# A change to a kernel

A Trainium2 kernel in raw Bass. Each change is traced through the code before it is run; then its result is given, and at the end why.

## The inputs

From the reference program:

~~~python
D_MODEL = 1024
BATCH = 1
SEQ = 256
DEPTH = 2
GRID_W = 64
CTX_LEN = 256
N_MIXERS = 2
GLA_HEADS = 4
GLA_DK = D_MODEL // 2
GLA_DV = D_MODEL
GLA_DK_HEAD = GLA_DK // GLA_HEADS
GLA_DV_HEAD = GLA_DV // GLA_HEADS
GLA_LOW_RANK = 16
GLA_GATE_NORM = 16.0
GLA_CHUNK = 64
ROPE_BASE = 10000.0
NA_HEADS = 16
NA_HEAD_DIM = D_MODEL // NA_HEADS
NA_KH = 8
NA_KW = 16
D_FF = 2816
CONV_W = 3
EPS = 1e-6
DEPTH_2 = 1
N_META = 16
D_MIX = D_MODEL
D_HYENA = D_MIX // 2
D_HGRN = D_MIX - D_HYENA
HYENA_ORDER = 2
SHORT_CONV = 3
FILTER_EMB = 33
FILTER_BANDS = (FILTER_EMB - 1) // 2
FILTER_HIDDEN = 64
DECAY_TARGET = 1e-2
FAST_DECAY_PCT = 0.3
SLOW_DECAY_PCT = 1.5
HGRN_HEAD_DIM = 128
HGRN_HEADS = D_HGRN // HGRN_HEAD_DIM
CHUNK = 64
N_GROUPS = 8
EXPERTS_PER_GROUP = 8
N_EXPERTS = N_GROUPS * EXPERTS_PER_GROUP
TOP_K = 2
D_EXPERT = D_MODEL // 2
MOE_BLOCK = 128
D_HYENA_PROJ = (HYENA_ORDER + 1) * D_HYENA
D_HGRN_PROJ = 5 * D_HGRN
D_IN_PROJ = D_HYENA_PROJ + D_HGRN_PROJ
def setup_inputs(seed=0):
    out = dict(first_inputs(seed))
    for name, value in second_inputs(seed + 1).items():
        if name != "x":
            out[name + "_2"] = value
    return out
def setup_inputs(seed=0):
    import zlib
    import numpy as np
    out = dict(_drawn_inputs(seed))
    spreads = {}
    factors = {'norm1_g': 3.395,
     'norm2_g': 3.411,
     'ffn_conv_b': 3.646,
     'gla_a_b': 3.18,
     'gla_norm_g': 5.121,
     'na_rpb': 7.567,
     'conv_b_2': 2.674,
     'filt_freq_2': 6.135,
     'hyena_norm_2': 5.34,
     'lb_fwd_2': 8.0,
     'lb_bwd_2': 8.0,
     'hgrn_norm_2': 6.954,
     'norm_mix_2': 3.166,
     'norm_ffn_2': 4.088,
     'norm_final_2': 5.642}
    for name, (base, spread) in spreads.items():
        noise = np.random.default_rng([zlib.crc32(name.encode()), seed]).standard_normal(out[name].shape)
        drawn = base * np.exp(spread * noise) if base else spread * noise
        out[name] = __import__('jax').numpy.asarray(drawn.astype(out[name].dtype))
    for name, factor in factors.items():
        out[name] = (out[name] * factor).astype(out[name].dtype)
    return out
~~~

## The kernel

This version passes the check below. Parts that the changes do not touch are left out, as marked.

~~~python
from contextlib import ExitStack
import numpy as np
import concourse.bass as bass
from concourse import mybir
F32 = mybir.dt.float32
I32 = mybir.dt.int32
U32 = mybir.dt.uint32
ALU = mybir.AluOpType
ACT = mybir.ActivationFunctionType
AX_X = mybir.AxisListType.X
P = 128
D = 1024
DC = D // P
NT = 256
TT = 512
# ... lines 16 to 19 left out
GRID = 64
NA_H, NA_KH, NA_KW = 16, 8, 16
N_META = 16
T2 = N_META + NT
NFFT = 2 * T2
NF = T2 + 1
HY = 512
HC = HY // P
# ... lines 28 to 34 stand in the diff
GATE_NORM = 16.0
FT = [(0, 128), (128, 128), (256, NF - 256)]
TTILE = [(0, 128), (128, 128), (256, T2 - 256)]
STILE = [(s, min(128, SLOTS - s)) for s in range(0, SLOTS, 128)]
# ... lines 39 to 50 left out
KR = {"desc": (0, 8), "valid": (8, 3), "eio": (11, 64), "iota": (75, SLOTS)}
KR_N = 75 + SLOTS
def first_block_slabs(d):
    def cols(w, c0, n):
        return w[:, c0:c0 + n].rearrange("(c p) n -> p c n", p=P)
# ... lines 56 to 65 left out
    def wide(w, names):
        for s, free in enumerate(names):
# ... lines 68 to 79 left out
def build(nc, d, out):
    ctx = ExitStack()
    with ctx:
        def sb(name, shape, dt=F32):
            return ctx.enter_context(nc.sbuf_tensor("s_" + name, shape, dt))
        class Sems(dict):
            def __missing__(self, name):
                self[name] = ctx.enter_context(nc.semaphore(name))
# ... lines 88 to 94 stand in the diff
        sq = sb("sq", [P, 2, TT])
        rstd = sb("rstd", [P, TT])
        cols = sb("cols", [P, NCOL])
        ka = sb("ka", [P, KA_N])
# ... lines 99 to 104 left out
        AW = (nc.sbuf_bytes_remaining // 4 if not callable(nc.sbuf_bytes_remaining) else nc.sbuf_bytes_remaining() // 4) - 64
        arena = sb("arena", [P, AW])
        def carve(start=0, tensor=None, limit=None):
            at = [start]
            flat = arena if tensor is None else tensor
            def take(*shape):
                n = int(np.prod(shape))
                v = flat[:, at[0]:at[0] + n]
                at[0] += n
                assert at[0] <= (limit or AW), (at[0], AW)
                if len(shape) == 2:
                    v = v.rearrange("p (a b) -> p a b", b=shape[1])
                if len(shape) == 3:
                    v = v.rearrange("p (a b c) -> p a b c", b=shape[1], c=shape[2])
                return v
            take.at = at
            return take
        def col(name, i, n=1, rows=P):
            o = COL[name][0] + i
            return cols[0:rows, o:o + n]
        ident = ka[:, 0:128]
# ... lines 126 to 130 left out
        g_qk, g_v, g_S = t(8, TT), t(4, D), t(2, 8, 256)
# ... lines 132 to 137 left out
        t = carve()
        f_act, f_t1 = t(FC, TT), t(4, TT)
        t = carve()
        n_q, n_k, n_v, n_o = t(DC, NT), t(DC, TT), t(4, D), t(DC, NT)
# ... lines 142 to 149 left out
        t = carve()
# ... lines 151 to 156 left out
        t = carve(b2_at)
        spec = t(2, 6, HY)
        spec_at = t.at[0]
        win, fw3, f_hs, f_hd = t(3, 2, HY), t(4, HY), t(3, HY), t(3, HY)
        f_h, f_z, f_w12, f_k = t(T2), t(T2), t(2, HID), t(T2)
# ... lines 162 to 174 stand in the diff
        r_sel = t(T2)
        t3 = carve(DC * T2, tensor=xflat, limit=DC * TT)
        kr, wr = t3(KR_N), t3(DC, NG + NE)
        r_lg, r_t1, r_t2 = t(3, NG + NE), t(3, NE), t(3, NE)
# ... lines 179 to 188 stand in the diff
        for n, (parts, kc, w, f) in enumerate(slabs):
            s = n % NRING
            count[s] = count.get(s, 0) + 16 * len(parts)
            place.append(slot(s)[:, 0:kc * w].rearrange("p (c n) -> p c n", n=w))
# ... lines 193 to 195 left out
        FIRST = {}
        n = 0
        for name, k in (("ada", 24), ("gla", 6), ("gla_out", 2), ("ffn0", 11), ("ffn0_out", 8), ("na", 6), ("na_out", 2),
                        ("ffn1", 11), ("ffn1_out", 8), ("in2", 8), ("out2", 2)):
# ... lines 200 to 207 stand in the diff
        e_in = [f"expert_in{i}" for i in range(6)]
        sems = S
        block = ctx.enter_context(nc.Block())
        class G:
            T, DV, m0, nc_, tail, scale, base = TT, 256, 0, 8, None, 1.0 / GATE_NORM, 0
# ... lines 213 to 225 left out
        class H:
            T, DV, m0, nc_, tail, scale, base = T2, 128, N_META, 4, (0, N_META), 1.0, 8
# ... lines 228 to 244 left out
        seen = [0, 0]
# ... lines 246 to 260 left out
        def _(sp):
            for n, (parts, kc, w, f) in enumerate(slabs):
                if free[n]:
                    sp.wait_ge(S[free[n][0]], free[n][1])
                for o, wd, view in parts:
                    sp.dma_start(place[n][:, :, o:o + wd], view).then_inc(S[landed[n][0]], 16)
            def expert_slab(e, b, part, wait):
                s, k = eslot(b, part)
                dst = slot(s)
                src = [d["w_gate_2"], d["w_up_2"], d["w_down_2"]][part]
# ... lines 271 to 277 left out
                sp.dma_start(dv, v).then_inc(S[e_in[s]], 16)
            def before_load(b, part):
                s, k = eslot(b, part)
                if k == 0:
                    if s < NRING:
                        last = max(i for i in range(len(slabs)) if i % NRING == s)
                        return lambda: sp.wait_ge(S[slabs[last][3][0]], slabs[last][3][1])
                    return lambda: sp.wait_ge(S["hyena_done"], 1)
                return None
            def used(b, part):
                i = 0 if (b, part) == (0, 0) else 1 if (b, part) == (0, 1) else (3 * b - 1 + part if part < 2 else 3 * b + 4)
                j = i - 6
                if j == 0 or j == 1:
                    return ("gu_mm", 1)
                bb, rr = divmod(j - 2, 3)
                return ("gu_mm", bb + 2) if rr < 2 else ("down_mm", bb + 1)
            def load(e, b, part):
                w = before_load(b, part)
                if w is None:
                    name, val = used(b, part)
                    w = lambda: sp.wait_ge(S[name], val)
                expert_slab(e, b, part, w)
            load(0, 0, 0)
            load(0, 0, 1)
            for b in range(2):
                load(b + 1, b + 1, 0)
                load(b + 1, b + 1, 1)
                load(b, b, 2)
            LOOPS = (NE - 4) // 2
            with sp.Fori(0, LOOPS) as i:
                for j in range(2):
                    b = 2 + j
                    for e0, part in ((b + 1, 0), (b + 1, 1), (b, 2)):
# ... lines 311 to 324 stand in the diff
            for i, n in enumerate((1024, 256, 128, 512)):
                pool.memset(ones[:, i, :], 1.0 / n).then_inc(S["ones_set"], 1)
            pool.memset(one1[:, :], 1.0).then_inc(S["ones_set"], 1)
            pool.memset(eps[:, :], EPS).then_inc(S["ones_set"], 1)
            pool.wait_ge(S["ffn_out_x"], 2 * DC)
            pool.memset(n_bias[:, :, :], 0.0).then_inc(S["zeroed"], 1)
            pool.wait_ge(S["zeroed"], 1)
# ... lines 332 to 339 left out
            for i, (t0, n) in enumerate(TTILE):
# ... lines 341 to 345 left out
            for i, (t0, n) in enumerate(TTILE):
# ... lines 347 to 349 left out
            pool.dma_start(f_w12[0:EMB, 0, :], d["filt_w1_2"]).then_inc(S["filt_in"], 16)
            pool.dma_start(f_w12[0:HID, 1, :], d["filt_w2_2"]).then_inc(S["filt_in"], 16)
            pool.wait_ge(S["proj_x"], 4 * DC)
            pool.dma_start(kr, d["k_route"]).then_inc(S["route_in"], 16)
            pool.dma_start(wr, d["w_route"].rearrange("(c p) n -> p c n", p=P)).then_inc(S["route_in"], 16)
            pool.memset(xg[:, :, SLOTS:SLOTS + WIN], 0.0).then_inc(S["zeroed"], 1)
            pool.memset(r_lg, 0.0).then_inc(S["zeroed"], 1)
        @block.tensor
        def _(pe):
            mm = pe.matmul
            def got(n):
                pe.wait_ge(S[landed[n][0]], landed[n][1])
                return place[n]
            def norm_sum(name, chunks, bank, T, n):
                q0, i = norms[name]
                for c in range(chunks):
                    pe.wait_ge(S["sq_ready"], q0 + c + 1)
                    mm(pb[bank][:, 0:T], ON[n], sq[:, (q0 + c) % 2, 0:T], start=c == 0, stop=c == chunks - 1)\
                        .then_inc(S["sq_used"], 1)
            def ffn(l, T):
                n0 = FIRST[f"ffn{l}"]
                pe.wait_ge(S["mod_h"], DC * (2 * l + 2))
                for j in range(FC // 2):
                    w = got(n0 + j)
                    for u in range(4):
# ... lines 375 to 381 left out
                        for c in range(DC):
                            last = mm(pb[i % 8][:, 0:T], w[:, c, o:o + 128], hT[:, c, 0:T], start=c == 0, stop=c == DC - 1)
# ... lines 384 to 424 left out
            def rope_turn(u):
# ... lines 426 to 428 left out
                mm(pb[4 + u % 2][:, 0:NT], kg[:, 0:128], g_qk[:, u, 0:NT], start=True, stop=True).then_inc(S["rope_mm"], 1)
# ... lines 430 to 620 left out
            mm(pb[0][0:HID, 0:T2], f_w12[0:EMB, 0, :], f_z[0:EMB, :], start=True, stop=True).then_inc(S["filt_mm"], 1)
            pe.wait_ge(S["filt_sin"], 1)
            mm(pb[1][0:HID, 0:T2], f_w12[0:HID, 1, :], f_h[0:HID, :], start=True, stop=True).then_inc(S["filt_mm"], 1)
            pe.wait_ge(S["filt_sin"], 2)
            pe.wait_ge(S["dft_in"], 9 * 16)
            for od in range(2):
# ... lines 627 to 634 left out
                for i in range(6):
                    f0, m = FT[i % 3]
                    src = f_hs if i < 3 else f_hd
# ... lines 638 to 677 left out
            for i, (t0, n) in enumerate(TTILE):
                for hf in range(2):
                    for c in range(4):
                        last = pe.transpose(pb[2 * i + hf][0:n, 128 * c:128 * c + 128], h2T[:, 4 * hf + c, t0:t0 + n], ident)
                    last.then_inc(S["h2_tr"], 1)
            pe.wait_ge(S["route_in"], 32)
            for i, (t0, n) in enumerate(TTILE):
                for c in range(DC):
                    last = mm(pb[7][0:n, 72 * i:72 * i + 72], h2T[:, c, t0:t0 + n], wr[:, c, :], start=c == 0, stop=c == DC - 1)
# ... lines 687 to 689 left out
            for i in range(3):
                for j in range(i + 1):
                    last = mm(pb[6][:, 64 * i:64 * i + 64], striu if j == i else one1[:, :], r_M[:, 2, j, :], start=j == 0, stop=j == i)
            for j in range(3):
                last = mm(pb[6][:, 192:256], one1[:, :], r_M[:, 2, j, :], start=j == 0, stop=j == 2)
            last.then_inc(S["pos_mm"], 1)
            pe.wait_ge(S["route_S"], 1)
            for c in range(DC):
                for hf in range(2):
                    g = 2 * c + hf
                    if g >= 4:
                        pe.wait_ge(S["xg_ev"], g - 3)
                    for k, (t0, n) in enumerate(TTILE):
                        last = mm(pb[g % 4][:, 0:T2], r_h2[0:n, k, 128 * c:128 * c + 128], r_S[0:n, k, T2 * hf:T2 * hf + T2], start=k == 0, stop=k == 2)
                    last.then_inc(S["xg_mm"], 1)
            pe.wait_ge(S["route_S"], 2)
            for s, (s0, m) in enumerate(STILE):
                if s >= 2:
                    pe.wait_ge(S["sgt_ev"], s - 1)
                for k, (t0, n) in enumerate(TTILE):
                    last = pe.transpose(pb[4 + s % 2][0:m, t0:t0 + n], r_Sg[0:n, k, s0:s0 + m], ident[0:n, 0:n])
# ... lines 711 to 763 stand in the diff
                for s, (s0, n) in enumerate(STILE):
                    last = mm(pb[m % 4][:, 0:T2], y_s[0:n, s, 128 * m:128 * m + 128], r_SgT[0:n, s, :], start=s == 0, stop=s == len(STILE) - 1)
                last.then_inc(S["comb_mm"], 1)
            pe.wait_ge(S["moe_x"], DC)
            norm_sum("nfin", DC, 7, T2, 1024)
        @block.scalar
        def _(act):
            A = act.activation
# ... lines 772 to 779 left out
            A(sc[:, :], col("c2", 0, 2 * DC), ACT.Silu).then_inc(S["sc_ready"], 1)
            def copies(n, mmsem, evsem, bank, dst, func=ACT.Copy, scale=None, ahead=0):
                for u in range(n):
# ... lines 783 to 785 left out
                    A(o, b, func, **({} if scale is None else {"scale": scale(u)})).then_inc(S[evsem], 1)
            def squares(name, chunks, src):
                q0, _ = norms[name]
                for c in range(chunks):
                    if q0 + c >= 2:
                        act.wait_ge(S["sq_used"], q0 + c - 1)
                    s = src(c)
                    A(sq[:, (q0 + c) % 2, 0:s.shape[1]], s, ACT.Square).then_inc(S["sq_ready"], 1)
            def sqrt(name, chunks, bank, T):
# ... lines 795 to 799 left out
                A(rstd[:, 0:T], pb[bank][:, 0:T], ACT.Sqrt, bias=eps[:, 0:1]).then_inc(S["rs_sqrt"], 1)
# ... lines 801 to 807 left out
            def ffn(l, T):
                for i in range(FC):
# ... lines 810 to 816 left out
                    A(f_t1[:, i % 4, 0:T], f_t1[:, i % 4, 0:T], ACT.Silu).then_inc(S["ffn_silu"], 1)
            for g in range(24):
# ... lines 819 to 821 left out
                A(ada_row[:, g % 2, :], pb[g % 2][0:2, :], ACT.Copy).then_inc(S["ada_row"], 1)
# ... lines 823 to 830 left out
            def gate_log(hd):
# ... lines 832 to 835 left out
                A(g_e2, pb[0][:, :], ACT.Abs, bias=col("gab", HEADS * dr + h)).then_inc(S["gl_abs"], 1)
                act.wait_ge(S["gl_abs"], hd + 1)
                A(g_e2, g_e2, ACT.Exp, scale=-1.0).then_inc(S["gl_exp"], 1)
                act.wait_ge(S["gl_exp"], hd + 1)
                A(g_e2, g_e2, ACT.Ln, bias=one1[:, 0:1]).then_inc(S["gl_ln"], 1)
            def decays(cf, hd):
# ... lines 842 to 846 left out
                A(cf.e2, cf.tg, ACT.Exp, scale=-cf.scale).then_inc(S["decay"], 1)
                A(cf.tg, cf.tg, ACT.Exp, scale=cf.scale).then_inc(S["decay"], 1)
                a, b = cf.m0, cf.m0 + cf.nc_ * CH
                A(cf.dk[:, a:b], cf.dm[:, a:b], ACT.Exp, scale=-cf.scale).then_inc(S["decay"], 1)
                A(cf.dm[:, a:b], cf.dm[:, a:b], ACT.Exp, scale=cf.scale).then_inc(S["decay"], 1)
                if hd >= 2:
                    act.wait_ge(S["o_mm"], n // 2)
                A(cf.e3[:, dr, :], cf.tb, ACT.Exp, scale=cf.scale).then_inc(S["decay"], 1)
                A(cf.tm, cf.tm, ACT.Exp, scale=cf.scale).then_inc(S["decay"], 1)
# ... lines 856 to 859 left out
                A(cf.e5[:, dr, 0:cf.nc_], v[:, :, CH - 1 if dr == 0 else 0], ACT.Exp, scale=cf.scale).then_inc(S["decay"], 1)
# ... lines 861 to 868 left out
            def scan_read(cf, h):
                no = h if cf is G else HEADS + h
                act.wait_ge(S["o_mm"], no + 1)
                for e in range(cf.DV // 128):
                    A(cf.o(h, e), pb[6 + e][:, 0:cf.T], ACT.Copy).then_inc(S["o_ev"], 1)
                act.wait_ge(S["o_ev"], 2 * h + 2 if cf is G else 8 + h + 1)
            gate_log(0)
            for hd in range(8):
# ... lines 877 to 883 left out
                A(g_sr[:, hd % 2, :], pb[1][:, :], ACT.Silu).then_inc(S["gla_r_ev"], 1)
# ... lines 885 to 900 left out
            def na_exp(i):
                act.wait_ge(S["na_max"], i + 1)
                A(n_s[:, i % 3, :], n_s[:, i % 3, :], ACT.Exp, bias=n_mx[:, i % 3, 1:2], accum_out=n_rs[:, i % 3, 0:1]).then_inc(S["na_exp"], 1)
            na_exp(0)
            for i in range(2 * NA_H):
# ... lines 906 to 911 left out
                A(n_pt[:, i % 2, :], pb[2 + i % 2][:, :], ACT.Copy).then_inc(S["na_pt"], 1)
                act.wait_ge(S["na_o_mm"], i + 1)
                p0 = 64 * (h % 2)
                A(n_o[p0:p0 + 64, h // 2, 128 * qt:128 * qt + 128], pb[4 + i % 2][p0:p0 + 64, 0:128], ACT.Copy).then_inc(S["na_o_ev"], 1)
# ... lines 916 to 927 left out
            for u in range(12):
                act.wait_ge(S["hy_mm"], u + 1)
                A(hy_u[:, u, :], pb[u % 4][:, 0:T2], ACT.Identity, bias=col("cb2", u), scale=col("cw2", 12 + u)).then_inc(S["hy_mid"], 1)
            copies(4, "hg_mm", "hg_ev", lambda u: pb[u % 4][:, 0:T2], lambda u: q_q[:, u, :], func=ACT.Silu)
            act.wait_ge(S["lb_diff"], 1)
            A(lbv[:, 0:8], lbv[:, 0:8], ACT.Exp).then_inc(S["lb_exp"], 1)
# ... lines 934 to 937 left out
            for u in range(8):
                A(q_lf[:, u, :], q_lf[:, u, :], ACT.Ln).then_inc(S["hg_lf"], 1)
# ... lines 940 to 946 left out
            for i in range(2):
                act.wait_ge(S["filt_arg"], i + 1)
                A(f_h[0:HID, :], f_k[0:HID, :], ACT.Sin).then_inc(S["filt_sin"], 1)
            for g in range(12):
# ... lines 951 to 953 left out
                A(spec[0:m, od, i, :], pb[4 + g % 2][0:m, :], ACT.Copy).then_inc(S["spec_ev"], 1)
            for od in range(2):
                for i, (t0, n) in enumerate(TTILE):
# ... lines 957 to 961 left out
                    A(u_tok[0:n, i, :], pb[i][0:n, :], ACT.Copy).then_inc(S["u_cp"], 1)
# ... lines 963 to 968 left out
            for i, (t0, n) in enumerate(TTILE):
                for hf in range(2):
                    act.wait_ge(S["h2_tr"], 2 * i + hf + 1)
                    A(r_h2[0:n, i, 512 * hf:512 * hf + 512], pb[2 * i + hf][0:n, :], ACT.Copy).then_inc(S["h2_cp"], 1)
            act.wait_ge(S["r_diff"], 1)
            A(r_oh[:, 4, :], r_oh[:, 4, :], ACT.Exp).then_inc(S["r_exp"], 1)
            act.wait_ge(S["r_diff"], 2)
            A(r_oh[:, 5, :], r_oh[:, 5, :], ACT.Exp).then_inc(S["r_exp"], 1)
            for c in range(DC):
                for hf in range(2):
                    g = 2 * c + hf
                    act.wait_ge(S["xg_mm"], g + 1)
                    A(xg[:, c, T2 * hf:T2 * hf + T2], pb[g % 4][:, 0:T2], ACT.Copy).then_inc(S["xg_ev"], 1)
            for s, (s0, m) in enumerate(STILE):
                act.wait_ge(S["sgt_tr"], s + 1)
# ... lines 984 to 1022 stand in the diff
            squares("nfin", DC, lambda c: zT[:, c, :])
            sqrt("nfin", DC, 7, T2)
            act.wait_ge(S["nfin_h"], DC)
# ... lines 1026 to 1028 left out
        def _(dve):
            steps = [0]
            def step(ins):
                steps[0] += 1
                ins.then_inc(S["dve_step"], 1)
                dve.wait_ge(S["dve_step"], steps[0])
            TTn, STT, TS = dve.tensor_tensor, dve.scalar_tensor_tensor, dve.tensor_scalar
# ... lines 1036 to 1039 left out
            def norm_mod(name, k, T):
# ... lines 1041 to 1044 left out
                dve.sem_inc(S["norm_done"], 1)
            def norm_plain(name, T, chunks, dst, src, gain, done):
                rsq(name, T)
                for c in range(chunks):
                    STT(out=dst(c), in0=src(c), scalar=gain(c), in1=rstd[:, 0:T], op0=ALU.mult, op1=ALU.mult).then_inc(S[done], 1)
                dve.wait_ge(S[done], chunks)
                dve.sem_inc(S["norm_done"], 1)
            def residual(m, mmsem, done, bank, T, l, part, ahead=0):
# ... lines 1053 to 1100 left out
            def gate_min(hd):
# ... lines 1102 to 1105 left out
                TS(g_tm, pb[0][:, :], col("gab", HEADS * dr + h), 0.0, ALU.add, ALU.min).then_inc(S["gl_min"], 1)
# ... lines 1107 to 1142 left out
            def decayed(cf, hd):
# ... lines 1144 to 1147 left out
                for i, (b, x) in enumerate(((cf.e2, k), (cf.tg, q), (cf.dk[:, a:z], k[:, a:z]), (cf.dm[:, a:z], q[:, a:z]),
                                            (cf.e3[:, dr, :], q), (cf.tm, k))):
                    dve.wait_ge(S["decay"], 7 * n + i + 1)
                    if i in (2, 3):
                        STT(out=b, in0=b, scalar=1.0, in1=x, op0=ALU.min, op1=ALU.mult).then_inc(S["decayed"], 1)
                    else:
                        TTn(b, b, x, ALU.mult).then_inc(S["decayed"], 1)
            def mask_scores(cf, hd):
# ... lines 1156 to 1168 left out
                dve.sem_inc(S["att_cp"], 1)
# ... lines 1170 to 1183 left out
            def gated(cf, h, name, base):
# ... lines 1185 to 1192 left out
                dve.sem_inc(S["norm_done"], 1)
# ... lines 1194 to 1208 left out
            def na_add(i):
# ... lines 1210 to 1216 left out
                TS(n_mx[:, i % 3, 1:2], n_mx[:, i % 3, 0:1], -1.0, None, ALU.mult).then_inc(S["na_max"], 1)
            na_add(0)
            for i in range(2 * NA_H):
# ... lines 1220 to 1223 left out
                TS(n_s[:, i % 3, :], n_s[:, i % 3, :], n_rs[:, i % 3, 1:2], None, ALU.mult).then_inc(S["na_p"], 1)
# ... lines 1225 to 1237 left out
            dve.sem_inc(S["lb_diff"], 1)
# ... lines 1239 to 1242 left out
            for u in range(8):
                dve.wait_ge(S["hg_ev"], 4 + u + 1)
                step(TS(q_lf[:, u, :], q_lf[:, u, :], lbv[:, 8 + u:9 + u], lbv[:, u:u + 1], ALU.mult, ALU.add))
                TS(q_k[:, u, :], q_lf[:, u, :], -1.0, 1.0, ALU.mult, ALU.add).then_inc(S["hg_k"], 1)
# ... lines 1247 to 1263 left out
            for i in range(2):
# ... lines 1265 to 1271 left out
                TS(k, k, 3.1415925, -3.1415925, ALU.min, ALU.max).then_inc(S["filt_arg"], 1)
# ... lines 1273 to 1311 left out
            dve.sem_inc(S["hyena_done"], 1)
# ... lines 1313 to 1317 left out
            dve.wait_ge(S["zeroed"], 3)
# ... lines 1319 to 1337 left out
            dve.sem_inc(S["r_diff"], 1)
# ... lines 1339 to 1348 left out
            dve.sem_inc(S["r_diff"], 1)
# ... lines 1350 to 1354 left out
            step(STT(out=oh[5], in0=oh[1], scalar=-2.0, in1=oh[5], op0=ALU.mult, op1=ALU.add))
# ... lines 1356 to 1368 left out
            cnt, incl, start = r_cnt[:, 0, :], r_cnt[:, 1, :], r_cnt[:, 2, :]
            step(dve.tensor_copy(cnt, pb[6][:, 192:256]))
            step(dve.tensor_tensor_scan(incl, one1[:, 0:NE], cnt, 0.0, ALU.mult, ALU.add))
            step(TTn(start, incl, cnt, ALU.subtract))
            step(TTn(r_t2, pb[6][:, 0:192].rearrange("p (t e) -> p t e", e=NE), start.unsqueeze(1).to_broadcast([P, 3, NE]), ALU.add))
            iota = kr[:, 75:75 + SLOTS]
            for k in range(2):
                step(TTn(r_t1, r_t2, r_M[:, k, :, :], ALU.mult))
                step(dve.tensor_reduce(sm[15 + k], r_t1, AX_X, ALU.add))
                step(TTn(sm[15 + k], sm[15 + k], valid, ALU.add))
                step(TS(sm[15 + k], sm[15 + k], -1.0, None, ALU.add))
            for i in range(3):
                step(TS(r_Sg[:, i, :], iota, sm[15][:, i:i + 1], None, ALU.is_equal))
                step(STT(out=r_S[:, i, :], in0=iota, scalar=sm[16][:, i:i + 1], in1=r_Sg[:, i, :], op0=ALU.is_equal, op1=ALU.add))
# ... lines 1383 to 1392 stand in the diff
                step(TTn(w_, exn, ex, ALU.add))
                step(TS(w_, w_, float(j), None, ALU.is_gt))
                step(STT(out=w_, in0=exn, scalar=float(j), in1=w_, op0=ALU.is_le, op1=ALU.mult))
                step(TS(a, exn, float(-WIN), float(WIN * (j + 1)), ALU.mult, ALU.add))
                step(TS(b, c0, float(-WIN), None, ALU.add))
# ... lines 1398 to 1411 stand in the diff
                step(TS(r_Sg[:, i, :], iota, sm[15][:, i:i + 1], sm[13][:, i:i + 1], ALU.is_equal, ALU.mult))
                for hf in range(2):
                    o = T2 * hf
                    step(TS(r_sel, iota[:, o:o + T2], sm[16][:, i:i + 1], sm[14][:, i:i + 1], ALU.is_equal, ALU.mult))
                    step(TTn(r_Sg[:, i, o:o + T2], r_Sg[:, i, o:o + T2], r_sel, ALU.add))
            dve.sem_inc(S["route_S"], 1)
# ... lines 1418 to 1459 stand in the diff
            dve.wait_ge(S["moe_x"], DC)
            norm_plain("nfin", T2, DC, lambda c: h2T[:, c, :], lambda c: zT[:, c, :], lambda c: col("nfin", c), "nfin_h")
def channel_columns(i):
# ... lines 1463 to 1471 left out
def bias_windows(rpb):
    rows = NT // GRID
    out = np.full((NA_H, rows, GRID, rows, GRID), -1e30, np.float32)
    for r in range(rows):
        for k in range(rows):
# ... lines 1477 to 1483 left out
    same = j[:, None] // (CH // 2) == j[None, :] // (CH // 2)
# ... lines 1485 to 1547 left out
~~~

## The check

Each version is built for the chip and then run in the instruction-level simulator with its race detector on. The run must end, and the outputs must be finite and agree with the reference within bounds. A version can fail by a data race, a semaphore race, a deadlock, NaN or inf, wrong values, a read of memory that it has not written, or a refusal by the build. The simulator fills memory that was never written with NaN and refuses most reads of bytes that still belong to an earlier tile.

## Change 1, to the kernel above

~~~diff
--- before.py
+++ after.py
@@ -28,7 +28,7 @@
 EMB, HID = 33, 64
 NE, NG, EPG = 64, 8, 8
 DE = 512
-WIN = 128
+WIN = 64
 SLOTS = 2 * T2
 EXTRA = SLOTS // WIN
 EPS = 1e-6
@@ -88,7 +88,7 @@
                 return self[name]
         S = Sems()
         pb = [ctx.enter_context(nc.psum_tensor(f"bank{i}", [P, 512], F32)) for i in range(8)]
-        NRING = 5
+        NRING = 4
         ring = sb("ring", [P, NRING, 4096])
         xT = sb("xT", [P, DC, TT])
         hT = sb("hT", [P, DC, TT])
@@ -162,13 +162,14 @@
         f_b = sq[:, 0, :]
         t = carve(spec_at)
         u_tok, yf, hy_tmp = t(3, HY), t(6, HY), t(2, HY)
-        slot5 = AW - 4096
-        t = carve(limit=slot5)
+        NB = NE + EXTRA
+        tail = AW - 2 * 4096
+        t = carve(limit=tail)
         r_at = t.at[0]
         r_h2, r_S, r_Sg = t(3, D), t(3, SLOTS), t(3, SLOTS)
-        t2 = carve(r_at, limit=slot5)
+        t2 = carve(r_at, limit=tail)
         e_xw, e_sg, e_hid = t2(2, DC, WIN), t2(2, DE), t2(2, DE)
-        e_hT, e_y = t2(2, 4, WIN), t2(2, D)
+        e_hT, e_y = t2(2, 4, WIN), t2(2, D // 2)
         t.at[0] = max(t.at[0], t2.at[0])
         r_SgT, xg_at = t(5, T2), t.at[0]
         xg = t(DC, SLOTS + WIN)
@@ -179,10 +180,10 @@
         r_sm = t(40, 3)
         r_oh = t(6, 24)
         r_M = t(3, 3, NE)
-        r_cnt, r_row, r_ti = t(6, NE), t(2, NE), t(2 * 72)
-        y_s = carve(xg_at, limit=slot5)(5, D)
+        r_cnt, r_row, r_ti = t(6, NE), t(2, NE), t(2 * NB + 1)
+        y_s = carve(xg_at, limit=tail)(5, D)
         def slot(n):
-            return ring[:, n, :] if n < NRING else arena[:, slot5:slot5 + 4096]
+            return ring[:, n, :] if n < NRING else arena[:, tail + 4096 * (n - NRING):tail + 4096 * (n - NRING + 1)]
         ysort = nc.dram_tensor("ysort", (SLOTS + 2 * WIN, D), F32, kind="Internal").ap()
         slabs = first_block_slabs(d)
         place, landed, free, owner, count = [], [], [], {}, {}
@@ -200,8 +201,6 @@
             FIRST[name] = n
             n += k
         assert n == len(slabs)
-        NB = NE + EXTRA
-        e_slot0 = len(slabs) % NRING
         def eslot(b, part):
             i = 3 * b + part if (b == 0 and part < 2) else (3 * b - 1 + part if part < 2 else 3 * b + 4)
             return i % 6, i // 6
@@ -311,14 +310,20 @@
                         name, val = used(e0, part)
                         expert_slab(2 * i + e0, e0, part,
                                     lambda: sp.wait_ge(S[name], 2 * i + val))
-            for b in range(2 + 2 * LOOPS, NB):
+            for b in range(2 + 2 * LOOPS, NE):
                 for bb, part in ((b + 1, 0), (b + 1, 1), (b, 2)):
-                    if bb >= NB:
-                        continue
-                    if bb == NE and part == 0:
-                        sp.wait_ge(S["tables"], 1)
-                    e = bb if bb < NE else sp.value_load(r_ti.bitcast(I32)[0:1, 72 + bb:73 + bb], min_val=0, max_val=NE - 1)
-                    load(e, bb, part)
+                    if bb < NE:
+                        load(bb, bb, part)
+            sp.wait_ge(S["tables"], 1)
+            table = r_ti.bitcast(I32)
+            n_extra = sp.value_load(table[0:1, 2 * NB:2 * NB + 1], min_val=0, max_val=EXTRA)
+            with sp.Fori(0, EXTRA) as j:
+                with sp.If(j < n_extra):
+                    e = sp.value_load(table[0:1, bass.ds(j + NB + NE, 1)], min_val=0, max_val=NE - 1)
+                    sp.wait_ge(S["extra_free"], j + 1)
+                    for part, src in enumerate((d["w_gate_2"], d["w_up_2"], d["w_down_2"])):
+                        v = src[bass.ds(e, 1), :, :].rearrange("o (c p) n -> p (o c) n", p=P)
+                        sp.dma_start(slot(part).rearrange("p (c n) -> p c n", n=src.shape[2]), v).then_inc(S["extra_in"], 16)
         @block.gpsimd
         def _(pool):
             pool.dma_start(xT[:, :, :], d["xT"].rearrange("(c p) t -> p c t", p=P)).then_inc(S["x_in"], 16)
@@ -711,53 +716,71 @@
                 last.then_inc(S["sgt_tr"], 1)
             pe.wait_ge(S["xg_ev"], 16)
             pe.wait_ge(S["sgt_ev"], 5)
+            pe.wait_ge(S["zeroed"], 4)
             def arrived(b, part, k):
                 s, k0 = eslot(b, part)
                 pe.wait_ge(S[e_in[s]], 16 * k + 16 * (k0 + 1))
                 return slot(s)
-            def gate_up(b, j, k, i=0):
+            def gate_up(j, w):
+                for c in range(DC):
+                    for part in range(2):
+                        last = mm(pb[j][64 * part:64 * part + 64, :], e_xw[:, j, c, :], w[part][:, c, :], start=c == 0, stop=c == DC - 1,
+                                  skip_group_check=True)
+                last.then_inc(S["gu_mm"], 1)
+            def turn(j):
+                for c in range(4):
+                    last = pe.transpose(pb[4][:, 128 * c:128 * c + 128], e_hid[:, j, 128 * c:128 * c + 128], ident)
+                last.then_inc(S["hid_tr"], 1)
+            def down(j, w):
+                for c in range(4):
+                    for hf in range(2):
+                        last = mm(pb[5 + j][64 * hf:64 * hf + 64, :], e_hT[:, j, c, :], w[:, c, 512 * hf:512 * hf + 512], start=c == 0, stop=c == 3,
+                                  skip_group_check=True)
+                last.then_inc(S["down_mm"], 1)
+            def gate_up_pass(b, j, k, i=0):
                 pe.wait_ge(S["xw"], i + b + 1)
-                for part in range(2):
-                    w = arrived(b, part, k).rearrange("p (c n) -> p c n", n=DE)
-                    if b >= 2:
-                        pe.wait_ge(S["hid"], i + b - 1)
-                    for c in range(DC):
-                        last = mm(pb[2 * j + part][:, :], e_xw[:, j, c, :], w[:, c, :], start=c == 0, stop=c == DC - 1)
-                last.then_inc(S["gu_mm"], 1)
-            def turn(b, j, i=0):
+                w = [arrived(b, part, k).rearrange("p (c n) -> p c n", n=DE) for part in range(2)]
+                if b >= 2:
+                    pe.wait_ge(S["hid"], i + b - 1)
+                gate_up(j, w)
+            def turn_pass(b, j, i=0):
                 pe.wait_ge(S["hid"], i + b + 1)
                 if b >= 1:
                     pe.wait_ge(S["hT_cp"], i + b)
-                for c in range(4):
-                    last = pe.transpose(pb[4][:, 128 * c:128 * c + 128], e_hid[:, j, 128 * c:128 * c + 128], ident)
-                last.then_inc(S["hid_tr"], 1)
-            def down(b, j, k, i=0):
+                turn(j)
+            def down_pass(b, j, k, i=0):
                 w = arrived(b, 2, k).rearrange("p (c n) -> p c n", n=D)
                 pe.wait_ge(S["hT_cp"], i + b + 1)
-                if b >= 1:
-                    pe.wait_ge(S["y_cp"], i + b)
-                for hf in range(2):
-                    for c in range(4):
-                        last = mm(pb[5 + hf][:, :], e_hT[:, j, c, :], w[:, c, 512 * hf:512 * hf + 512], start=c == 0, stop=c == 3)
-                last.then_inc(S["down_mm"], 1)
-            gate_up(0, 0, 0)
+                if b >= 2:
+                    pe.wait_ge(S["y_cp"], i + b - 1)
+                down(j, w)
+            gate_up_pass(0, 0, 0)
             for b in range(2):
-                turn(b, b % 2)
-                gate_up(b + 1, (b + 1) % 2, 0)
-                down(b, b % 2, 0)
+                turn_pass(b, b % 2)
+                gate_up_pass(b + 1, (b + 1) % 2, 0)
+                down_pass(b, b % 2, 0)
             LOOPS = (NE - 4) // 2
             with pe.Fori(0, LOOPS) as i:
                 for b in (2, 3):
-                    turn(b, b % 2, 2 * i)
-                    gate_up(b + 1, (b + 1) % 2, i, 2 * i)
-                    down(b, b % 2, i, 2 * i)
-            for b in range(2 + 2 * LOOPS, NB):
-                turn(b, b % 2)
-                if b + 1 < NB:
-                    gate_up(b + 1, (b + 1) % 2, 0)
-                down(b, b % 2, 0)
+                    turn_pass(b, b % 2, 2 * i)
+                    gate_up_pass(b + 1, (b + 1) % 2, i, 2 * i)
+                    down_pass(b, b % 2, i, 2 * i)
+            for b in range(2 + 2 * LOOPS, NE):
+                turn_pass(b, b % 2)
+                if b + 1 < NE:
+                    gate_up_pass(b + 1, (b + 1) % 2, 0)
+                down_pass(b, b % 2, 0)
+            n_extra = pe.value_load(r_ti.bitcast(I32)[0:1, 2 * NB:2 * NB + 1], min_val=0, max_val=EXTRA)
+            with pe.Fori(0, EXTRA) as j:
+                with pe.If(j < n_extra):
+                    pe.wait_ge(S["extra_in"], 48 * j + 48)
+                    pe.wait_ge(S["xw"], j + NE + 1)
+                    gate_up(0, [slot(part).rearrange("p (c n) -> p c n", n=DE) for part in range(2)])
+                    pe.wait_ge(S["hid"], j + NE + 1)
+                    turn(0)
+                    pe.wait_ge(S["hT_cp"], j + NE + 1)
+                    down(0, slot(2).rearrange("p (c n) -> p c n", n=D))
             pe.wait_ge(S["ys_in"], 5 * 16)
-            pe.wait_ge(S["y_cp"], NB)
             for m in range(DC):
                 if m >= 4:
                     pe.wait_ge(S["moe_x"], m - 3)
@@ -984,39 +1007,59 @@
                 A(r_SgT[0:m, s, :], pb[4 + s % 2][0:m, 0:T2], ACT.Copy).then_inc(S["sgt_ev"], 1)
             act.wait_ge(S["tables"], 1)
             rows = r_ti.bitcast(I32)
-            def silu(b, j, i=0):
+            def silu(j):
+                A(e_sg[0:64, j, :], pb[j][0:64, :], ACT.Silu).then_inc(S["silu"], 1)
+            def turned(j):
+                A(e_hT[:, j, :, :], pb[4][:, :].rearrange("p (a b) -> p a b", a=4)[:, :, 0:WIN], ACT.Copy).then_inc(S["hT_cp"], 1)
+            def y_rows(j, row):
+                for hf in range(2):
+                    act.dma_start(ysort[bass.ds(row, WIN), 512 * hf:512 * hf + 512], e_y[64 * hf:64 * hf + 64, j, :]).then_inc(S["y_out"], 16)
+            def silu_pass(b, j, i=0):
                 act.wait_ge(S["gu_mm"], i + b + 1)
                 if b >= 2:
                     act.wait_ge(S["hid"], i + b - 1)
-                A(e_sg[:, j, :], pb[2 * j][:, :], ACT.Silu).then_inc(S["silu"], 1)
-            def turned(b, j, i=0):
+                silu(j)
+            def turned_pass(b, j, i=0):
                 act.wait_ge(S["hid_tr"], i + b + 1)
                 if b >= 2:
                     act.wait_ge(S["down_mm"], i + b - 1)
-                A(e_hT[:, j, :, :].rearrange("p a b -> p (a b)"), pb[4][:, :], ACT.Copy).then_inc(S["hT_cp"], 1)
-            def y_out(b, j, i=0):
+                turned(j)
+            def y_pass(b, j, i=0):
                 row = act.value_load(rows[0:1, bass.ds(i + b, 1)], min_val=0, max_val=SLOTS)
                 act.wait_ge(S["y_cp"], i + b + 1)
                 if b >= 1:
-                    act.wait_ge(S["y_out"], 16 * i + 16 * b)
-                act.dma_start(ysort[bass.ds(row, WIN), :], e_y[:, j, :]).then_inc(S["y_out"], 16)
-            silu(0, 0)
+                    act.wait_ge(S["y_out"], 32 * i + 32 * b)
+                y_rows(j, row)
+            silu_pass(0, 0)
             for b in range(2):
-                turned(b, b % 2)
-                silu(b + 1, (b + 1) % 2)
-                y_out(b, b % 2)
+                turned_pass(b, b % 2)
+                silu_pass(b + 1, (b + 1) % 2)
+                y_pass(b, b % 2)
             LOOPS = (NE - 4) // 2
             with act.Fori(0, LOOPS) as i:
                 for b in (2, 3):
-                    turned(b, b % 2, 2 * i)
-                    silu(b + 1, (b + 1) % 2, 2 * i)
-                    y_out(b, b % 2, 2 * i)
-            for b in range(2 + 2 * LOOPS, NB):
-                turned(b, b % 2)
-                if b + 1 < NB:
-                    silu(b + 1, (b + 1) % 2)
-                y_out(b, b % 2)
-            act.wait_ge(S["y_out"], 16 * NB)
+                    turned_pass(b, b % 2, 2 * i)
+                    silu_pass(b + 1, (b + 1) % 2, 2 * i)
+                    y_pass(b, b % 2, 2 * i)
+            for b in range(2 + 2 * LOOPS, NE):
+                turned_pass(b, b % 2)
+                if b + 1 < NE:
+                    silu_pass(b + 1, (b + 1) % 2)
+                y_pass(b, b % 2)
+            act.wait_ge(S["y_out"], 32 * NE)
+            act.sem_inc(S["extra_free"], 1)
+            n_extra = act.value_load(rows[0:1, 2 * NB:2 * NB + 1], min_val=0, max_val=EXTRA)
+            with act.Fori(0, EXTRA) as j:
+                with act.If(j < n_extra):
+                    row = act.value_load(rows[0:1, bass.ds(j + NE, 1)], min_val=0, max_val=SLOTS)
+                    act.wait_ge(S["gu_mm"], j + NE + 1)
+                    silu(0)
+                    act.wait_ge(S["hid_tr"], j + NE + 1)
+                    turned(0)
+                    act.wait_ge(S["y_cp"], j + NE + 1)
+                    y_rows(0, row)
+                    act.wait_ge(S["y_out"], 32 * j + 32 * (NE + 1))
+                    act.sem_inc(S["extra_free"], 1)
             for s, (s0, n) in enumerate(STILE):
                 act.dma_start(y_s[0:n, s, :], ysort[s0:s0 + n, :]).then_inc(S["ys_in"], 16)
             act.wait_ge(S["moe_x"], DC)
@@ -1383,10 +1426,12 @@
             dve.sem_inc(S["route_S"], 1)
             ex, exn, tmp, w_ = r_cnt[0:1, 3, :], r_cnt[0:1, 4, :], r_cnt[0:1, 5, :], r_row[0:1, 0, :]
             c0, s0, eio = cnt[0:1, :], start[0:1, :], kr[0:1, 11:75]
-            tab_r, tab_e = r_ti[0:1, 0:72], r_ti[0:1, 72:144]
+            tab_r, tab_e = r_ti[0:1, 0:NB], r_ti[0:1, NB:2 * NB]
             step(TS(ex, c0, float(WIN), None, ALU.is_gt))
-            step(STT(out=ex, in0=c0, scalar=float(2 * WIN), in1=ex, op0=ALU.is_gt, op1=ALU.add))
+            for k in range(2, -(-T2 // WIN)):
+                step(STT(out=ex, in0=c0, scalar=float(k * WIN), in1=ex, op0=ALU.is_gt, op1=ALU.add))
             step(dve.tensor_tensor_scan(exn, one1[0:1, 0:NE], ex, 0.0, ALU.mult, ALU.add))
+            step(dve.tensor_copy(r_ti.bitcast(I32)[0:1, 2 * NB:2 * NB + 1], exn[:, NE - 1:NE]))
             step(TTn(exn, exn, ex, ALU.subtract))
             for j in range(EXTRA):
                 a, b = r_row[0:1, 1, :], tmp
@@ -1398,14 +1443,14 @@
                 step(TTn(a, a, b, ALU.min))
                 step(TTn(a, a, s0, ALU.add))
                 step(TTn(a, a, w_, ALU.mult))
-                step(dve.tensor_reduce(r_sm[0:1, 20 + j, 0:1], a, AX_X, ALU.add))
+                step(dve.tensor_reduce(r_sm[0:1, 24 + j, 0:1], a, AX_X, ALU.add))
                 step(TTn(a, eio, w_, ALU.mult))
-                step(dve.tensor_reduce(r_sm[0:1, 20 + j, 1:2], a, AX_X, ALU.add))
-                step(dve.tensor_reduce(r_sm[0:1, 20 + j, 2:3], w_, AX_X, ALU.add))
-                step(TS(r_sm[0:1, 20 + j, 2:3], r_sm[0:1, 20 + j, 2:3], -float(SLOTS), float(SLOTS), ALU.mult, ALU.add))
-                step(TTn(r_sm[0:1, 20 + j, 0:1], r_sm[0:1, 20 + j, 0:1], r_sm[0:1, 20 + j, 2:3], ALU.add))
-                step(dve.tensor_copy(tab_r.bitcast(I32)[:, NE + j:NE + j + 1], r_sm[0:1, 20 + j, 0:1]))
-                step(dve.tensor_copy(tab_e.bitcast(I32)[:, NE + j:NE + j + 1], r_sm[0:1, 20 + j, 1:2]))
+                step(dve.tensor_reduce(r_sm[0:1, 24 + j, 1:2], a, AX_X, ALU.add))
+                step(dve.tensor_reduce(r_sm[0:1, 24 + j, 2:3], w_, AX_X, ALU.add))
+                step(TS(r_sm[0:1, 24 + j, 2:3], r_sm[0:1, 24 + j, 2:3], -float(SLOTS), float(SLOTS), ALU.mult, ALU.add))
+                step(TTn(r_sm[0:1, 24 + j, 0:1], r_sm[0:1, 24 + j, 0:1], r_sm[0:1, 24 + j, 2:3], ALU.add))
+                step(dve.tensor_copy(tab_r.bitcast(I32)[:, NE + j:NE + j + 1], r_sm[0:1, 24 + j, 0:1]))
+                step(dve.tensor_copy(tab_e.bitcast(I32)[:, NE + j:NE + j + 1], r_sm[0:1, 24 + j, 1:2]))
             step(dve.tensor_copy(tab_r.bitcast(I32)[:, 0:NE], s0))
             dve.sem_inc(S["tables"], 1)
             for i in range(3):
@@ -1418,42 +1463,58 @@
             dve.wait_ge(S["xg_ev"], 16)
             dve.wait_ge(S["zeroed"], 3)
             dve.wait_ge(S["sgt_ev"], 5)
+            dve.memset(e_hid[64:128, :, :], 0.0).then_inc(S["zeroed"], 1)
             rows = r_ti.bitcast(I32)
-            def window(b, j, i=0):
+            def window(j, row):
+                dve.tensor_copy(e_xw[:, j, :, :], xg[:, :, bass.ds(row, WIN)]).then_inc(S["xw"], 1)
+            def hidden(j):
+                TTn(e_hid[0:64, j, :], e_sg[0:64, j, :], pb[j][64:128, :], ALU.mult).then_inc(S["hid"], 1)
+            def y_copy(j):
+                dve.tensor_copy(e_y[:, j, :], pb[5 + j][:, :]).then_inc(S["y_cp"], 1)
+            def window_pass(b, j, i=0):
                 row = dve.value_load(rows[0:1, bass.ds(i + b, 1)], min_val=0, max_val=SLOTS)
                 if b >= 2:
                     dve.wait_ge(S["gu_mm"], i + b - 1)
-                dve.tensor_copy(e_xw[:, j, :, :], xg[:, :, bass.ds(row, WIN)]).then_inc(S["xw"], 1)
-            def hidden(b, j, i=0):
+                window(j, row)
+            def hidden_pass(b, j, i=0):
                 dve.wait_ge(S["silu"], i + b + 1)
                 if b >= 2:
                     dve.wait_ge(S["hid_tr"], i + b - 1)
-                TTn(e_hid[:, j, :], e_sg[:, j, :], pb[2 * j + 1][:, :], ALU.mult).then_inc(S["hid"], 1)
-            def y_copy(b, j, i=0):
+                hidden(j)
+            def y_copy_pass(b, j, i=0):
                 dve.wait_ge(S["down_mm"], i + b + 1)
                 if b >= 2:
-                    dve.wait_ge(S["y_out"], 16 * i + 16 * (b - 1))
-                dve.tensor_copy(e_y[:, j, 0:512], pb[5][:, :])
-                dve.tensor_copy(e_y[:, j, 512:1024], pb[6][:, :]).then_inc(S["y_cp"], 1)
-            window(0, 0)
-            window(1, 1)
-            hidden(0, 0)
+                    dve.wait_ge(S["y_out"], 32 * i + 32 * (b - 1))
+                y_copy(j)
+            window_pass(0, 0)
+            window_pass(1, 1)
+            hidden_pass(0, 0)
             for b in range(2):
-                window(b + 2, b % 2)
-                hidden(b + 1, (b + 1) % 2)
-                y_copy(b, b % 2)
+                window_pass(b + 2, b % 2)
+                hidden_pass(b + 1, (b + 1) % 2)
+                y_copy_pass(b, b % 2)
             LOOPS = (NE - 4) // 2
             with dve.Fori(0, LOOPS) as i:
                 for b in (2, 3):
-                    window(b + 2, b % 2, 2 * i)
-                    hidden(b + 1, (b + 1) % 2, 2 * i)
-                    y_copy(b, b % 2, 2 * i)
-            for b in range(2 + 2 * LOOPS, NB):
-                if b + 2 < NB:
-                    window(b + 2, b % 2)
-                if b + 1 < NB:
-                    hidden(b + 1, (b + 1) % 2)
-                y_copy(b, b % 2)
+                    window_pass(b + 2, b % 2, 2 * i)
+                    hidden_pass(b + 1, (b + 1) % 2, 2 * i)
+                    y_copy_pass(b, b % 2, 2 * i)
+            for b in range(2 + 2 * LOOPS, NE):
+                if b + 2 < NE:
+                    window_pass(b + 2, b % 2)
+                if b + 1 < NE:
+                    hidden_pass(b + 1, (b + 1) % 2)
+                y_copy_pass(b, b % 2)
+            n_extra = dve.value_load(rows[0:1, 2 * NB:2 * NB + 1], min_val=0, max_val=EXTRA)
+            with dve.Fori(0, EXTRA) as j:
+                with dve.If(j < n_extra):
+                    row = dve.value_load(rows[0:1, bass.ds(j + NE, 1)], min_val=0, max_val=SLOTS)
+                    dve.wait_ge(S["extra_free"], j + 1)
+                    window(0, row)
+                    dve.wait_ge(S["silu"], j + NE + 1)
+                    hidden(0)
+                    dve.wait_ge(S["down_mm"], j + NE + 1)
+                    y_copy(0)
             for m in range(DC):
                 dve.wait_ge(S["comb_mm"], m + 1)
                 TTn(zT[:, m, :], zT[:, m, :], pb[m % 4][:, 0:T2], ALU.add).then_inc(S["moe_x"], 1)
~~~

### Trace

1. Hunks in order.
- WIN goes 128 to 64, so EXTRA = 544 // 64 = 8.
- NRING goes 5 to 4.
- MoE carving: `tail = AW - 2 * 4096`, NB = 72, and `e_y` halves.
- `r_ti` is 2*72+1 = 145 wide, and `slot` serves 4 and 5 from the arena.
- `e_slot0` goes.
- SP: 64 fixed blocks, then a `Fori`/`If` over extras with `extra_free` and `extra_in`.
- PE: gate and up share bank j, down uses bank 5+j, and an extras loop is added.
- ACT: half-height silu, strided `e_hT` copy, two DMAs per block, an extras loop.
- DVE table: more compares, count at index 144, scratch rows 24+j.
- DVE passes: `e_hid` memset, half-height `hidden`, one `y_copy`, an extras loop.

2. Space. The ring gives up 4096 floats per partition and AW grows by the same amount. New tail = old AW + 4096 - 8192 = old `slot5`, so the MoE limit stays. `xg` is 8*608 = 4864 (was 5376), `e_xw` is 1024, `e_y` 1024, and `r_ti` grows by one float. Everything fits.

3. Does `y_s` still fit inside `xg`? It needs 5*1024 = 5120 and `xg` has 4864, so 256 floats spill. The next carve is `r_sel = t(T2)`, 272 floats, ending at 5136. `r_sel` is last used in the DVE weighting loop before the second `route_S`, while the `y_s` DMAs are issued after every `y_out` wait. `r_sm` and `r_ti` lie beyond 5136. The spill lands on dead bytes.

4. Slots. (0,0), (0,1), (1,0), (1,1) take slots 0 to 3 and wait on the last four slabs. (0,2) has index 4, is not below NRING, and waits `hyena_done`; (2,0) takes slot 5 with the same wait. Slot 4 is the old `slot5` range, loaded after the same kind of waits as before. Slot 5 is arena space above the old AW, which front-based carves did not reach. Whether any consumer of the first-block slabs holds more than four at once is decided in left-out lines.

5. SP tail. The loop ends at i=29, b=3, with (62,0), (62,1), (61,2). The rest gives (63,0), (63,1), (62,2), (63,2). For (63,0): i=188, slot 2, j=182, divmod(180,3)=(60,0), so `gu_mm` 62. The earlier occupant 182 is (61,0), freed at 62. For (62,2): 190, `down_mm` 61, occupant (60,2). Both are right.

6. Table arithmetic. -(-272//64) = 5, so the compares run for k = 1..4 and ex = ceil(c/64)-1 up to c = 272. The sum of ex is at most 8, because it cannot exceed the sum of (c-1)/64, below 8.5. The inclusive total is copied from `exn[:, NE-1:NE]` to index 144 before the subtraction turns it exclusive. With j=exn, `a` is 64, limited to c-64, plus the start, so an extra window stays inside its own expert. Extras go after all primaries and spoil no neighbour. Scratch rows 24..31 are within 40; any other users of those rows would be in left-out lines. SP reads 136+j, which is `tab_e` at NE+j; ACT and DVE read 64+j.

7. Bounds. Row is at most 544 and 544+64 = 608, equal to the width of `xg`, whose last 64 columns the pool zeroes. `ysort` has 672 rows. The final reads cover 0:544; primaries and extras together write all the experts' rows.

8. Gate/up in one bank. Output is `pb[j][64 * part:64 * part + 64, :]` with a 64-column stationary operand, at start partitions 0 and 64. Would the second `start=True` clear the first group? The Trainium skill's PSUM page confines the clearing to the quadrants written; part 0 has quadrants 0-1, part 1 has 2-3. The two groups stay independent. Both use all 128 rows, so they are not different row tiles. The same holds for `down` in bank 5+j. Whether `skip_group_check` is accepted is not printed.

9. `hidden`: in0 `e_sg[0:64]` in SBUF, in1 `pb[j][64:128]` in PSUM, output partitions 0:64. Is the start mismatch legal? The skill's VectorE page limits the refusal and the hang to two SBUF inputs in different quadrants; here one is PSUM. Sizes are 64x512 each.

10. `turn` transposes all 128 rows of `e_hid`. Rows 64:128 are written by `dve.memset(e_hid[64:128, :, :], 0.0)`, giving `zeroed` 4 after DVE waited for 3, and PE waits for 4. The range 2048..3072 aliases `r_h2`, last read by the xg matmuls; `xg_ev` 16 was awaited first. No NaN enters, and the ACT copy takes columns 0:64 of each 128.

11. Pipeline waits, block b with j=b%2.
- `gate_up` waits `hid` b-1, so the reads of bank j by block b-2 (silu, then hidden) are over.
- `down` waits `y_cp` b-1, freeing bank 5+j; the old one-block wait suited the shared banks.
- `turn` waits `hT_cp` b for bank 4.
- `y_copy` waits `y_out` 32(b-1), and ACT issues block b-1's DMAs only after 32(b-1), so no later increment can fill in. At b=2 that is 32; at i=29, b=3: 32*58+64 = 1920 = 32*60 with block 61, correct.
- ACT issues a block's two DMAs only after the previous block's 32 arrived, so overlapping `ysort` rows are ordered.

12. Counts. DVE windows: 0..3, then 4..63, 64 in all. Hidden: 0..2, 3..62, 63. y_copy: 0..63. PE extras wait `xw` j+65 and `hid` j+65; these match. For block 63, `eslot` gives k0=31 for part 0, so 512: 32 fills of slot 2. Correct.

13. Extras. ACT waits `y_out` 2048, then increments `extra_free` to 1. By then down(63) is finished, so overwriting slots 0, 1, 2 is safe. Trip 0: SP loads to `extra_in` 48, DVE copies the window, PE, silu, hidden, turn, copy, down, y_copy, DMAs to 2080 = 32*65, `extra_free` 2. Trip 1 repeats with 96, 66 and 2112. With n_extra = 3, trips 3..7 are skipped by all four engines through the same count. No cycle appears. The count is written before `tables`; PE reaches its load after `zeroed` 4, later in DVE order.

14. Removed `pe.wait_ge(S["y_cp"], NB)`: the combining matmuls write banks 0..3, whose readers finished before the last `y_cp`, which precedes `y_out` and then `ys_in` 80. The chain still orders them. `y_s` over `xg` is ordered by the same chain.

15. Weighing: no printed line gives a failure. The riskiest new accesses are the two interleaved groups in `pb[j]`, closed by their disjoint quadrants and the `hid` wait, and the transpose over unused rows, closed by the memset with `zeroed` 4. Among what remains open are the four-slot ring against left-out slab holders, and builder acceptance of `If` and `value_load` on the tensor queue. The forecast is a pass.

Verdict before the run: it passes the check (chance of passing: 79 in 100).

### Result

The version passed the check.

## Why change 1 passed

A near version failed with a data race:

~~~text
RaceCondition: Serialization hazard (Pool instruction with Q7 core 4 writing SBUF partitions 64-79 then Pool instruction with Q7 core 0 writing SBUF partitions 64-79): the earlier instruction is Pool instruction #66 and engine Pool is only synchronized with Pool instructions through #12 when the current instruction issues; two Q7 cores both reading, or both writing, the same 16 SBUF partitions at the same time can corrupt data and hang the Pool engine (seen on trn2 hardware). Make the Pool engine wait for the earlier instruction's completion before it issues the current one.
Earlier instruction:
[cut]
~~~

From that version to this one:

~~~diff
--- before.py
+++ after.py
@@ -360,5 +360,4 @@
             pool.memset(xg[:, :, SLOTS:SLOTS + WIN], 0.0).then_inc(S["zeroed"], 1)
             pool.memset(r_lg, 0.0).then_inc(S["zeroed"], 1)
-            pool.memset(e_hid[64:128, :, :], 0.0).then_inc(S["zeroed"], 1)
         @block.tensor
         def _(pe):
@@ -1463,6 +1462,7 @@
             dve.sem_inc(S["route_S"], 1)
             dve.wait_ge(S["xg_ev"], 16)
-            dve.wait_ge(S["zeroed"], 4)
+            dve.wait_ge(S["zeroed"], 3)
             dve.wait_ge(S["sgt_ev"], 5)
+            dve.memset(e_hid[64:128, :, :], 0.0).then_inc(S["zeroed"], 1)
             rows = r_ti.bitcast(I32)
             def window(j, row):
~~~

The easiest place to break was the zero fill of `e_hid[64:128, :, :]`. `hidden` writes only rows 0:64, yet `turn` transposes all 128, so the fill covers the upper rows.

The near version issued that fill as a Pool memset directly after `pool.memset(r_lg, 0.0)`, with no wait between. By the message, the later Pool instruction's core 0 writes partitions 64-79, which fits a start at partition 64, because cores are counted from the operand's start partition. The earlier instruction's core 4 writes the same partitions, which fits a start at 0. Instruction #66 is likely the `r_lg` memset; the message does not name it. The deciding rule comes from the message: two Q7 cores writing the same 16 partitions need a completion wait between the instructions.

The passing version uses `dve.memset(e_hid[64:128, :, :], 0.0).then_inc(S["zeroed"], 1)`, so no Q7 core touches the fill. The two Pool memsets that stood just before it, of `xg` and `r_lg`, both start at partition 0, so each core keeps its own partitions. DVE first waits for `zeroed` 3, and `pe.wait_ge(S["zeroed"], 4)` orders the fill before the transposes.

The trace in hindsight. The forecast was right. Step 10 decided it, through the DVE memset and `zeroed` 4. It did not consider what the same fill would do on Pool.

Step 10 is false in one place: it says the aliased range was "last read by the xg matmuls". The fill covers floats 2048 to 3071, the third tile of `r_h2`, in rows 64:128. That tile has n = 16, so those matmuls read only rows 0:16 there. Step 6's formula ex = ceil(c/64)-1 is also false at c = 0, where the compares give 0 and not -1; the bound of 8 still holds when only experts with tokens are summed.

Recounting 2048, 2080 and 2112 for `y_out`, 512 for slot 2's arrivals and 5136 for the end of `r_sel` confirms them.

Steps 4, 6 and 8 left open the slab holders, the scratch rows and `skip_group_check`. The pass settles these for this checker and input; chip behaviour was not run.

To carry over. When a fill of a partial partition range is added on the Pool engine, compare its start partition with that of the preceding Pool instructions. A different start can put two Q7 cores on the same 16 partitions unless a completion wait stands between them.
